# A change to a kernel

A Trainium2 kernel in raw Bass. Each change is traced through the code before it is run; then its result is given, and at the end why.

## The inputs

From the reference program:

~~~python
D_MODEL = 1024
BATCH = 1
SEQ = 512
DEPTH = 1
SSD_EXPAND = 2
D_INNER = SSD_EXPAND * D_MODEL
SSD_HEAD_DIM = 64
SSD_HEADS = D_INNER // SSD_HEAD_DIM
SSD_GROUPS = 8
SSD_STATE = 128
SSD_CONV = 5
SSD_CHUNK = 128
CONV_DIM = D_INNER + 2 * SSD_GROUPS * SSD_STATE
ATTN_HEAD_DIM = 64
ATTN_Q_HEADS = D_MODEL // ATTN_HEAD_DIM
ATTN_KV_HEADS = 4
ATTN_WIDTH = ATTN_Q_HEADS * ATTN_HEAD_DIM
KV_WIDTH = ATTN_KV_HEADS * ATTN_HEAD_DIM
WINDOW = 128
BLOCK = 128
N_BUCKETS = 32
MAX_DISTANCE = 128
D_FF = 4 * D_MODEL
EPS = 1e-6
IN_SPLITS = (D_INNER, CONV_DIM, 2 * SSD_HEADS, ATTN_WIDTH, KV_WIDTH, KV_WIDTH, 2 * D_MODEL)
N_IN = sum(IN_SPLITS)
N_MEM = 256
MIX_WIDTH = D_MODEL
M_HEADS = 4
M_WIDTH = MIX_WIDTH // 2
M_DV = M_WIDTH // M_HEADS
M_DK = M_DV // 2
CONV_K = 4
CHUNK = 64
F_BIAS_LO = 3.0
F_BIAS_HI = 6.0
A_HEADS = 4
A_DV = 128
A_WIDTH = A_HEADS * A_DV
Q_LORA = 256
KV_LORA = 128
NOPE_DIM = 128
ROPE_DIM = 64
A_QK = NOPE_DIM + ROPE_DIM
ROPE_THETA = 10000.0
X_HEADS = 4
def setup_inputs(seed=0):
    out = dict(first_inputs(seed))
    for name, value in second_inputs(seed + 1).items():
        if name != "x":
            out[name + "_2"] = value
    return out
def setup_inputs(seed=0):
    import zlib
    import numpy as np
    out = dict(_drawn_inputs(seed))
    spreads = {}
    factors = {'d_skip': 2.787,
     'attn_sink': 8.0,
     'norm_mix_g_2': 4.614,
     'conv_b_2': 7.895,
     'b_igate_2': 64.0,
     'm_out_g_2': 8.0,
     'cq_norm_g_2': 8.0,
     'ckv_norm_g_2': 6.325,
     'qk_norm_q_2': 8.0,
     'qk_norm_k_2': 8.0,
     'a_out_g_2': 7.409,
     'norm_x_g_2': 8.0,
     'norm_mem_g_2': 8.0,
     'xq_norm_g_2': 8.0,
     'xk_norm_g_2': 8.0,
     'norm_ffn_g_2': 4.51}
    for name, (base, spread) in spreads.items():
        noise = np.random.default_rng([zlib.crc32(name.encode()), seed]).standard_normal(out[name].shape)
        drawn = base * np.exp(spread * noise) if base else spread * noise
        out[name] = __import__('jax').numpy.asarray(drawn.astype(out[name].dtype))
    for name, factor in factors.items():
        out[name] = (out[name] * factor).astype(out[name].dtype)
    return out
~~~

## The kernel

This version passes the check below. Parts that the changes do not touch are left out, as marked.

~~~python
from contextlib import ExitStack
import numpy as np
import concourse.bass as bass
from concourse import mybir
F32 = mybir.dt.float32
F32R = mybir.dt.float32r
I32 = mybir.dt.int32
ALU = mybir.AluOpType
ACT = mybir.ActivationFunctionType
AX = mybir.AxisListType
P = 128
S = 512
T = S // P
# ... lines 14 to 17 left out
D_INNER, GROUPS, STATE, HEADS, HD = 2048, 8, 128, 32, 64
R = HEADS // GROUPS
# ... lines 20 to 33 left out
A_HEADS, NOPE, ROPE, A_DV = 4, 128, 64, 128
A_QK = NOPE + ROPE
# ... lines 36 to 40 left out
def build_program(nc, io, out):
    ctx = ExitStack()
    with ctx:
# ... lines 44 to 66 left out
        with nc.sbuf_tensor("a_free_hi", [P, 16, S], F32) as a_free_hi, nc.sbuf_tensor("a_free_lo", [P, 16, S], F32) as a_free_lo:
# ... lines 68 to 73 left out
        arena = sb("arena", [P, ARENA])
# ... lines 75 to 126 left out
        column("qn", io["qk_norm_q_2"][:, 0:NOPE], 1)
        column("kn", io["qk_norm_k_2"][:, 0:NOPE], 1)
# ... lines 129 to 161 left out
        def cols_pe(pe, first, last, bank):
            for i in range(first, last):
                n = col_tile_rows(i)
                mm = pe.transpose(bank[:, (i - first) * P:(i - first) * P + n], col_in[0:n, i, :], ident[0:n, 0:n])
            mm.then_inc(col_turned, 1)
        def cols_act(act, first, last, bank):
            act.wait_ge(col_turned, 1 if first == 0 else 2)
            for i in range(first, last):
                n = col_tile_rows(i)
                act.activation(cols[:, i * P:i * P + n], bank[:, (i - first) * P:(i - first) * P + n], ACT.Copy)
# ... lines 172 to 179 left out
        class Linear:
            made = []
            panels = blocks = 0
            def __init__(self, n, kb, w, offs, src):
                self.n, self.kb, self.w, self.offs, self.src = n, kb, w, offs, src
                self.parts = 1
# ... lines 186 to 203 left out
        def pair(c0, c1, width):
            L = Linear(1, DB, 2 * width, [j * P for j in range(2 * width // P)],
                       lambda i: [w_in[:, :, c:c + width] for c in (c0, c1)])
            L.parts = 2
# ... lines 208 to 242 left out
        L_low.parts = 4
# ... lines 244 to 247 left out
        L_uq.parts = 3
        L_uq.pieces = [(0, 1, P, n * 64, 64, w[:, LOW_HEADS:M_HEADS]) for n, w in enumerate(qk_weights)]
        L_uq.pieces.append((P, 2, 768, 0, 768, rows_of(io["w_uq_2"][0])))
        L_gate_m = [Linear(1, DB, 256, [0, 128], column_panels(w_in2, 1024, 1))]
        L_ukv = Linear(1, 1, 1024, [0] * 2 * T, lambda i: rows_of(io["w_ukv_2"][0]))
        L_gate_m.append(Linear(1, DB, 256, [0, 128], column_panels(w_in2, 1280, 1)))
# ... lines 254 to 266 left out
        acc_free = sem("acc_free")
# ... lines 268 to 278 left out
        def landed_at(panel):
            return 16 * sum(L.parts * len([i for i in range(L.n) if L.p0 + i <= panel and (panel - L.p0 - i) % 2 == 0])
# ... lines 281 to 306 left out
        def pe_panel(pe, L, i, j0, X, koff=0, ntok=S, only=None, ready=None, ks=None):
# ... lines 308 to 314 left out
            for j, off in enumerate(L.offs):
                if only is not None and j != only:
# ... lines 317 to 371 left out
        def pe_panel_with_root(pe, L, i, at):
            pe_panel(pe, L, i, i, h_x, only=0)
            pe_panel(pe, L, i, i, h_x, only=1, ks=range(0, at))
            root_sum_pe(pe, 0)
            pe_panel(pe, L, i, i, h_x, only=1, ks=range(at, at + 2))
            root_row_pe(pe)
            pe_panel(pe, L, i, i, h_x, only=1, ks=range(at + 2, DB))
        def pe_panel_tokens(pe, L, i, j0, X, only=None, width=None, between=None, between_k=0):
            xh, xl = X
            slot = (L.p0 + j0) % 2
            width = width or L.w
            for j in range(T // 2):
                if only is not None and j != only:
                    continue
                blk = L.b0 + i * L.nb + j
                pe.wait_ge(acc_free, blk - 3)
                for t in range(2):
                    tok = slice((2 * j + t) * P, (2 * j + t + 1) * P)
                    for k in range(L.kb):
                        if t and between and k == between_k:
                            between()
                        if j == t == 0:
                            wait_quarter(pe, L, i, k)
                        wh, wl = (w[:, slot, k * width:(k + 1) * width] for w in (w_hi, w_lo))
                        for n, (a, b) in enumerate(((xh, wh), (xl, wh), (xh, wl))):
                            mm = pe.matmul(banks[blk % 4][:, t * width:(t + 1) * width], a[:, k, tok], b,
                                           start=(k == 0 and n == 0), stop=(k == L.kb - 1 and n == 2))
                mm.then_inc(acc_ready, 1)
# ... lines 400 to 418 left out
        h_x = (h_hi, h_lo)
# ... lines 420 to 423 left out
        def pe_to_features(pe, src, tiles, nb, ring=banks[4:8], ready=None, first=0):
            for b in range(first, nb):
# ... lines 426 to 434 left out
        def act_to_features(act, dst, d0, nb, gain, tiles, ring=banks[4:8], first=0):
            for b in range(first, nb):
# ... lines 437 to 439 left out
                scale = gain(b) if gain else 1.0
                act.activation(dst[0][:, d0 + b, 0:tiles * P], ring[b % len(ring)][:, 0:tiles * P], ACT.Copy,
                               scale=scale).then_inc(tp_hi, 1)
        def dve_to_features(dve, dst, d0, nb, gain, tiles, ring=banks[4:8], first=0):
            for b in range(first, nb):
# ... lines 445 to 448 left out
                hi = dst[0][:, d0 + b, 0:tiles * P].bitcast(F32)
                lo = dst[1][:, d0 + b, 0:tiles * P]
                if gain:
                    ins = dve.scalar_tensor_tensor(lo, src, gain(b), hi, ALU.mult, ALU.subtract)
# ... lines 453 to 485 left out
        NSQ, NACC = [A(8192, 512), A(8704, 512)], A(9216, 512)
# ... lines 487 to 500 left out
        def square_act(act, src):
# ... lines 502 to 509 left out
            dst = square_ring(n)[(b - 1) % 2] if b else NACC
            act.activation(dst, src, ACT.Square).then_inc(nx_sq, 1)
# ... lines 512 to 617 left out
        def unscaled_act(act, gain, ready, dst=h_x, slow=False):
            for b in range(DB):
                act.wait_ge(*ready(b))
                act.activation(dst[0][:, b, :], xT[:, b, :], ACT.Copy, scale=colv(gain, b)).then_inc(nx_hi, 1)
# ... lines 622 to 626 left out
            if gain in ("mix2", "norm_x"):
# ... lines 628 to 630 left out
        def unscaled_dve(dve, gain, b, dst=h_x, src=None):
# ... lines 632 to 634 left out
            dve.scalar_tensor_tensor(dst[1][:, b, :], src, colv(gain, b), dst[0][:, b, :].bitcast(F32), ALU.mult, ALU.subtract).then_inc(nx_lo, 1)
        def unscaled_sums_dve(dve, gain):
            for b in range(DB):
                square_dve(dve, b)
            unscaled_root_dve(dve, gain)
        def residual_dve(dve, L, dst, gain, beside=None):
            for b in range(DB + 1):
# ... lines 642 to 646 left out
                if b:
                    unscaled_dve(dve, gain, b - 1, dst)
                    square_dve(dve, b - 1)
            unscaled_root_dve(dve, gain)
        def unscaled_root_dve(dve, gain):
            if gain in ("mix2", "norm_x"):
                root_dve(dve)
                if gain == "mix2":
# ... lines 655 to 662 left out
        def post_act(act, n, gain):
            root_act(act)
            split_high_act(act, (L_mlp[0][0][0], L_u)[n], 1)
            for b in range(DB):
                act.wait_ge(nx_add, DB * n + b + 1)
                if b >= 2:
                    act.wait_ge(nx_lo, NORM_AT[gain] + b - 1)
# ... lines 670 to 673 left out
                act.activation(h_hi[:, b, :], xT[:, b, :], ACT.Copy, scale=colv(gain, b)).then_inc(nx_hi, 1)
# ... lines 675 to 677 left out
            if gain == "mix2":
# ... lines 679 to 681 left out
        def post_dve(dve, post_gain, gain):
            root_dve(dve)
            for b in range(DB + 2):
                if b < DB:
                    dve.scalar_tensor_tensor(YA[:, b, :], YA[:, b, :], colv(post_gain, b), NROW[:], ALU.mult, ALU.mult).then_inc(nx_post, 1)
                if b >= 2:
                    unscaled_dve(dve, gain, b - 2, src=SUM_BANK[b % 2][:] if b > 2 else None)
            unscaled_sums_dve(dve, gain)
# ... lines 690 to 695 left out
        def start_pe(pe):
# ... lines 697 to 708 left out
            for k in range(DB):
# ... lines 710 to 714 left out
                pe_pieces(pe, L_dt, h_x, range(k, k + 1))
# ... lines 716 to 735 left out
        def start_dve(dve):
# ... lines 737 to 743 left out
            dve_to_features(dve, h_x, 0, DB, gain_of("pre_mix"), T, START_RING)
# ... lines 745 to 785 left out
        def act_evac(act, L, dst):
            for b in range(L.n * L.nb):
                act.wait_ge(acc_ready, L.b0 + b + 1)
                act.activation(dst(b), acc(L, b), ACT.Copy).then_inc(acc_free, 1)
# ... lines 790 to 794 left out
        CHD = A(o, 256).rearrange("p (n d h) -> p n d h", n=T, d=2); o += 256
# ... lines 796 to 802 left out
        def dt_stage_pe(pe):
            pe_pieces(pe, L_ssd[0][0], h_x, range(0, 2))
# ... lines 805 to 811 left out
            pe_pieces(pe, L_ssd[0][0], h_x, range(2, DB))
            pe.wait_ge(cols_ready, 2)
            pe_pieces(pe, L_ssd[0][1], h_x, range(0, DB))
# ... lines 815 to 885 left out
        PB = [A(SSD_O, 3072).rearrange("p (b s) -> p b s", b=6), A(SSD_O + 3072, 3072).rearrange("p (b s) -> p b s", b=6)]
# ... lines 887 to 963 left out
        def conv_dve(dve, g, b):
            L, j = ssd_block(L_ssd[g], b)
            src, dst = acc(L, j), PB[g % 2][:, b, :]
# ... lines 967 to 969 left out
            for k in others:
                s = k - mid
                lo, hi = max(0, -s), S - max(0, s)
                ins = dve.scalar_tensor_tensor(dst[:, lo:hi], src[:, lo + s:hi + s], colv(f"conv_w{k}", conv_column(g, b)), dst[:, lo:hi],
# ... lines 974 to 977 left out
        def conv_act(act, g, b):
            L, j = ssd_block(L_ssd[g], b)
            dst = PB[g % 2][:, b, :]
            if b < 4:
                act.wait_ge(acc_free, L.b0 + j + 1)
                act.activation(dst, dst, ACT.Silu).then_inc(conv_done, 1)
# ... lines 984 to 1027 left out
        def states_dve(dve, g):
            for n in range(3):
# ... lines 1030 to 1037 left out
                kept = CHD[:, n, :, g * R:(g + 1) * R].unsqueeze(3).broadcast_to([P, 2, R, HD])
                d_h_f = "p d (h f) -> p d h f"
                dve_link(dve.tensor_tensor(both_states(n).rearrange(d_h_f, h=R), both_states(n - 1).rearrange(d_h_f, h=R), kept, ALU.mult))
# ... lines 1041 to 1086 left out
        def chunk_steps_pool(pool, g, c):
# ... lines 1088 to 1091 left out
            for dst, m, d in ((forward, m_le, 0), (backward, m_ge, 1)):
                pool.tensor_tensor(dst.rearrange(hl, h=R), masked(m), over(head_c(DTA, d, c, g), P), ALU.mult).then_inc(dm_part, 1)
# ... lines 1094 to 1135 left out
        def gnorm_act(act, g):
# ... lines 1137 to 1143 left out
            preload(act, ACT.Exp if g + 1 < GROUPS else ACT.Sigmoid)
# ... lines 1145 to 1160 left out
        def gate_act(act, L, b, dst, c0):
            act.wait_ge(acc_ready, L.b0 + b + 1)
            act.activation(dst, acc(L, b), ACT.Sigmoid, bias=colv("b_gate", c0 + b)).then_inc(acc_free, 1)
# ... lines 1164 to 1167 left out
        def attn_sigmoid_act(act, b):
            act.activation(ATTN_GATE[b], ATTN_GATE[b], ACT.Sigmoid, bias=colv("b_gate", DB + b)).then_inc(gate_made, 1)
# ... lines 1170 to 1173 left out
        def ssd_block_pe(pe, g, b, ks=None):
            if g == GROUPS:
                pe_panel(pe, L_gate_ssd, b // 2, b // 2, h_x, only=b % 2, ks=ks)
                return
            L, j = ssd_block(L_ssd[g], b)
            if b < 4:
                pe_panel(pe, L, 0, 0, h_x, only=j, ks=ks)
            else:
                pe_panel_tokens(pe, L, 0, 0, h_x, only=j)
        def ssd_stage_pe(pe):
# ... lines 1184 to 1186 left out
            for g in range(GROUPS):
# ... lines 1188 to 1193 left out
                for c in range(T):
                    for b in PE_BLOCKS[c]:
                        scores = lambda g=g, c=c: chunk_scores_pe(pe, g, c)
                        if b >= 4 and g + 1 < GROUPS:
                            L, j = ssd_block(L_ssd[g + 1], b)
                            pe_panel_tokens(pe, L, 0, 0, h_x, only=j, between=scores)
# ... lines 1200 to 1214 left out
        HIGH_BY_ACT = list(range(L_ssd[1][0].p0, L_gate_ssd.p0)) + [L_attn[1][0].p0, L_attn[1][1].p0] + [L_mlp[0][0][0].p0 + 1, L_u.p0 + 1] + [L.p0 for L in (L_va, L_low, L_vb, *L_gate_m)] + [L_out2.p0 + 2, L_out2.p0 + 3] + [L_kx.p0, L_qx.p0, L_qx.p0 + 1, L_vx.p0]
# ... lines 1216 to 1299 left out
        def ssd_out_pe(pe):
# ... lines 1301 to 1305 left out
            pe_panel(pe, L_attn[0][0], 0, 0, h_x, only=0)
# ... lines 1307 to 1495 left out
        def window_pe(pe):
            pe_panel(pe, L_attn[0][0], 0, 0, h_x, only=1)
            pe_linear(pe, L_attn[0][1], h_x)
            window_v_pe(pe, 0)
            hooks = {}
            def parts(u, L, b=0):
                for n in range(DB // PART):
                    hooks[u + n] = [lambda n=n: pe_panel(pe, L, 0, 0, h_x, only=b, ks=range(n * PART, (n + 1) * PART))]
            for g in range(1, KV_HEADS):
                u = UNITS * (g - 1)
                for b in range(2):
                    parts(u + AT_Q + b * DB // PART, L_attn[g][0], b)
                parts(u + AT_KV, L_attn[g][1])
                parts(u + AT_GATE, L_gate_attn[g - 1])
                hooks[u + AT_V].append(lambda g=g: window_v_pe(pe, g))
            for u, b in GATE_TAIL:
                parts(u, L_gate_attn[b])
# ... lines 1513 to 1746 left out
        def mix_pe(pe):
# ... lines 1748 to 1752 left out
            for i in range(L_o.n):
# ... lines 1754 to 1756 left out
                for j in range(2):
                    pe_panel(pe, L_o, i, i, a_x, only=j)
# ... lines 1759 to 1761 left out
        def x_turned_pe(pe, first):
            pe.wait_ge(x_loaded, 16)
            for b in (first, first + 1):
# ... lines 1765 to 1769 left out
        def mix_act(act):
# ... lines 1771 to 1779 left out
            for i, gains in enumerate((io["qk_norm_q_2"], io["qk_norm_k_2"])):
                act.dma_start(m_ge[:, i * ROPE:(i + 1) * ROPE], gains[0, NOPE:A_QK].partition_broadcast(P)).then_inc(gains_loaded, 16)
# ... lines 1782 to 1824 left out
        def mlp_pe(pe, k):
            for half in range(2):
                L1, L2 = L_mlp[k][half]
                if half:
                    pe_linear(pe, L1, h_x)
                else:
                    pe_panel_rows(pe, L1, 0, h_x, normed(("pre_mlp", "ffn")[k]), ready_high=normed_high(("pre_mlp", "ffn")[k]))
# ... lines 1832 to 1834 left out
                    with pe.Fori(0, L1.n // 2 - 1) as i:
                        for j in range(2):
                            pe_panel(pe, L1, i * 2 + (2 + j), j, h_x)
# ... lines 1838 to 1922 left out
        RING = [A(2048, 512), A(2560, 512)]
        EW = A(3072, 1280)
        ROW = [r[0:4, :] for r in (a_free_lo[:, 8, :], A(4352, 512), a_free_lo[:, 9, :], a_free_hi[:, 8, :])]
        DECAY_ROWS = A(4352, 512)
        GATE_PARTS = [A(9268 + 16 * i, 16).rearrange("p (t h) -> p t h", t=T) for i in range(7)]
        VM = A(4864, T * 5 * 129).rearrange("p (t h f) -> p t h f", t=T, h=5)
        OM = A(7444, 2048).rearrange("p (t f) -> p t f", t=T)
        CONV_IN = [a_free_hi[:, b, :] for b in (13, 14, 5, 6)]
# ... lines 1931 to 1950 left out
        TURNED = [A(o, 256).rearrange("p (h f) -> p h f", h=A_HEADS) for o in (4096, 9492)]
        QT = [flat(t, 0, 3)[:, 768 * i:768 * (i + 1)] for t in (a_free_hi, a_free_lo) for i in range(2)]
        RT = [A(3072 + 256 * t, 256) for t in range(T)]
# ... lines 1954 to 1956 left out
        VL = flat(a_free_lo, 11, 4).rearrange("p (h t f) -> p h t f", h=A_HEADS, t=T)
        QN, KN = a_free_hi[:, 4:8, :], a_free_lo[:, 4:8, :]
# ... lines 1959 to 1964 left out
        lt = {k: sem("lt_" + k) for k in ("ang", "sin", "table", "ss", "root", "inverse", "low", "kr", "red", "qn", "kn", "turn", "kept")}
# ... lines 1966 to 1988 left out
        def rope_tables_act(act):
            act.wait_ge(lt["ang"], 1)
            k, c = A(2176, 128), A(2304, 128)
            for dst, src, sign in ((SINM, k, -1.0), (SINP, k, 1.0), (COS, c, 1.0)):
                act.activation(dst.rearrange("p t f -> p (t f)"), src, ACT.Sin, scale=sign).then_inc(lt["sin"], 1)
        def rope_gains_pool(pool):
            pool.wait_ge(lt["sin"], 3)
            pool.wait_ge(gains_loaded, 32)
            for first, c_table, s_table in ((ROPE, AK, BK), (0, AQ, BQ)):
                g1, g2 = (m_ge[:, first + 32 * i:first + 32 * i + 32].unsqueeze(1).broadcast_to([P, T, 32]) for i in range(2))
                for dst, wave, gain in ((c_table[:, :, 0:32], COS, g1), (c_table[:, :, 32:64], COS, g2),
                                        (s_table[:, :, 0:32], SINM, g2), (s_table[:, :, 32:64], SINP, g1)):
                    pool.tensor_tensor(dst, wave, gain, ALU.mult).then_inc(lt["table"], 1)
# ... lines 2002 to 2011 left out
        def conv_dve2(dve):
# ... lines 2013 to 2015 left out
            for b in range(5):
                if b < 4:
                    dst, src = RING[b % 2], CONV_IN[b]
                    if b >= 2:
                        dve.wait_ge(sp_lo, b - 1)
                    dve_link(dve.tensor_scalar(dst, src, colv(f"conv2_w{CONV2 - 1}", b), colv("conv_b2", b), ALU.mult, ALU.add))
                    for k in range(CONV2 - 1):
# ... lines 2023 to 2027 left out
                        ins = dve.scalar_tensor_tensor(dst[:, sh:S], src[:, 0:S - sh], colv(f"conv2_w{k}", b), dst[:, sh:S], ALU.mult, ALU.add)
# ... lines 2029 to 2032 left out
                    dve.wait_ge(ml["uc"], b)
                    split_dve(dve, RING[(b - 1) % 2], b - 1)
        def conv_act2(act, b):
            act.wait_ge(ml["conv"], b + 1)
            act.activation(RING[b % 2], RING[b % 2], ACT.Silu).then_inc(ml["uc"], 1)
            act.wait_ge(ml["uc"], b + 1)
            split_act(act, RING[b % 2], b)
        def head_block(h):
            return L_low.b0 + T // 2 + h if h < LOW_HEADS else L_uq.b0
        def key_dve(dve, h):
            p0 = 64 * (h % 2)
            dve.wait_ge(acc_ready, head_block(h) + 1)
            dve.tensor_copy(KM[p0:p0 + 64, h // 2, :], banks[head_block(h) % 4][64:P, :]).then_inc(ml["km"], 1)
        def query_copy_act(act, h):
            p0 = 64 * (h % 2)
            act.wait_ge(acc_ready, head_block(h) + 1)
            act.wait_ge(ml["km"], h + 1)
            act.activation(QM[p0:p0 + 64, h // 2, :], banks[head_block(h) % 4][0:64, :], ACT.Copy).then_inc(acc_free, 1)
        def gates_dve(dve):
            r2, e, u, lnu, d1, m, lf = GATE_PARTS
            f = GATES[:, :, M_HEADS:2 * M_HEADS]
            key_dve(dve, 0)
            key_dve(dve, 1)
            dve.wait_ge(acc_free, L_low.b0 + T // 2)
            dve_link(dve.tensor_tensor(GATES, GATES, colv("if_bias", 0, 8).unsqueeze(1).broadcast_to([P, T, 2 * M_HEADS]), ALU.add))
            dve.scalar_tensor_tensor(r2, f, -1.0, f, ALU.mult, ALU.min).then_inc(ml["dve"], 1)
            key_dve(dve, 2)
            dve.wait_ge(ml["act"], 1)
            dve.tensor_scalar(u, e, 1.0, None, ALU.add).then_inc(ml["dve"], 1)
            dve.wait_ge(ml["dve"], 2)
# ... lines 2063 to 2077 stand in the diff
            r2, e, u, lnu = GATE_PARTS[0:4]
            query_copy_act(act, 0)
            query_copy_act(act, 1)
            act.wait_ge(ml["dve"], 1)
            act.activation(e, r2, ACT.Exp).then_inc(ml["act"], 1)
            query_copy_act(act, 2)
            act.wait_ge(ml["dve"], 2)
            act.activation(lnu, u, ACT.Ln).then_inc(ml["act"], 1)
        def tokens_act(act, L, i, dst, func=ACT.Copy, width=None, only=None):
            width = width or L.w
            for j in range(T // 2):
                if only is not None and j != only:
                    continue
                act.wait_ge(acc_ready, L.b0 + i * L.nb + j + 1)
                for t in range(2):
                    row = 2 * j + t
                    out_ = dst(row)
                    src = acc(L, i * L.nb + j)[:, t * width:(t + 1) * width]
                    if len(out_.shape) == 3:
                        src = src.rearrange("p (h f) -> p h f", h=out_.shape[1])
                    ins = act.activation(out_, src, func, scale=nstat[:, row:row + 1])
                ins.then_inc(acc_free, 1)
        def cq_act(act, j):
            tokens_act(act, L_cq, 0, lambda t: CQT[:, t, :], only=j)
        def ckv_act(act, j):
            tokens_act(act, L_low, 0, lambda t: CKT[:, t, :], width=LOW_W, only=j)
        def low_rank_squares_act(act, parts):
            unused = flat(a_free_hi, 4, 4)
            for c, n, src in parts:
                for t in range(T):
# ... lines 2108 to 2130 left out
        def q_block_act(act, i):
# ... lines 2132 to 2134 left out
            act.activation(QT[t][:, j * 384:(j + 1) * 384], bank, ACT.Copy)
# ... lines 2136 to 2138 left out
        def q_root_act(act, t):
            act.wait_ge(lt["red"], 2 * t + 2)
            c = 12 + 8 * t
            act.activation(lstat[:, c:c + 4], lstat[:, c:c + 4], ACT.Sqrt, scale=1.0 / NOPE, bias=eps_col)
            act.activation(lstat[:, c + 4:c + 8], lstat[:, c + 4:c + 8], ACT.Sqrt, scale=1.0 / ROPE, bias=eps_col).then_inc(lt["root"], 1)
        def q_sums_dve(dve, i):
# ... lines 2145 to 2148 left out
            dve.tensor_reduce(lstat[:, c:c + 2], sq[:, :, 0:NOPE], AX.X, ALU.add)
            dve.tensor_reduce(lstat[:, c + 4:c + 6], sq[:, :, NOPE:A_QK], AX.X, ALU.add).then_inc(lt["red"], 1)
        def q_norm_dve(dve, t):
            c = 12 + 8 * t
            q = QT[t].rearrange("p (h f) -> p h f", h=A_HEADS)
            dve.wait_ge(lt["root"], t + 2)
            dve_link(dve.reciprocal(lstat[:, c:c + 8], lstat[:, c:c + 8]))
            dve.tensor_tensor(q[:, :, 0:NOPE], q[:, :, 0:NOPE], lstat[:, c:c + 4].unsqueeze(2).broadcast_to([P, A_HEADS, NOPE]), ALU.mult)
            dve_link(dve.tensor_tensor(TURNED[0], q[:, :, NOPE:A_QK], lstat[:, c + 4:c + 8].unsqueeze(2).broadcast_to([P, A_HEADS, ROPE]), ALU.mult))
            tables = (w[:, t:t + 1, :].broadcast_to([P, A_HEADS, ROPE]) for w in (AQ, BQ))
            rotate_dve(dve, TURNED[0], TURNED[1], *tables, [RT[t].rearrange("p (h f) -> p h f", h=A_HEADS)]).then_inc(lt["qn"], 1)
        def k_block_act(act, i):
            t, j = i // 2, i % 2
            kv = acc(L_ukv, i).rearrange("p (h f) -> p h f", h=2)
            act.wait_ge(acc_ready, L_ukv.b0 + i + 1)
            act.activation(KT[t][:, j * 256:(j + 1) * 256].rearrange("p (h f) -> p h f", h=2), kv[:, :, 0:NOPE], ACT.Copy)
            act.activation(VL[:, 2 * j:2 * j + 2, t, :], kv[:, :, NOPE:256], ACT.Copy)
            act.wait_ge(lt["red"], 2 * T + max(i - 3, 0))
            act.activation(K_SQUARES[i % 4], kv[:, :, 0:NOPE], ACT.Square).then_inc(acc_free, 1)
        def k_sums_dve(dve, i):
            t, j = i // 2, i % 2
            c = 44 + 4 * t + 2 * j
            dve.wait_ge(acc_free, L_ukv.b0 + i + 1)
            dve.tensor_reduce(lstat[:, c:c + 2], K_SQUARES[i % 4], AX.X, ALU.add).then_inc(lt["red"], 1)
        def k_root_act(act):
            act.wait_ge(lt["red"], 4 * T)
            act.activation(lstat[:, 44:60], lstat[:, 44:60], ACT.Sqrt, scale=1.0 / NOPE, bias=eps_col).then_inc(lt["root"], 1)
        def k_norm_dve(dve):
            dve.wait_ge(lt["root"], T + 2)
            dve_link(dve.reciprocal(lstat[:, 44:60], lstat[:, 44:60]))
            for t in range(T):
                k = KT[t].rearrange("p (h f) -> p h f", h=A_HEADS)
                r = lstat[:, 44 + 4 * t:48 + 4 * t].unsqueeze(2).broadcast_to([P, A_HEADS, NOPE])
                dve.tensor_tensor(k, k, r, ALU.mult).then_inc(lt["kn"], 1)
        def turned_bank(f):
            return banks[4 + f % 4] if f < 6 else banks[(L_gate_m[1].b0 + f - 4) % 4]
        def turn_pe(pe, f):
            if f >= 6:
                pe.wait_ge(acc_free, L_gate_m[1].b0 + f - 7)
            elif f >= 4:
                pe.wait_ge(lt["kept"], f - 3)
            bank = turned_bank(f)
            if f < 4:
                pe.wait_ge(lt["qn"], f + 1)
                parts = [(h * P, QT[f][:, h * A_QK:h * A_QK + NOPE]) for h in range(A_HEADS)]
            elif f < 6:
                first = 2 * (f - 4)
                pe.wait_ge(lt["qn"], first + 2)
                parts = [(c * 256 + n * P, RT[first + n][:, c * P:(c + 1) * P]) for c in range(2) for n in range(2)]
            else:
                pe.wait_ge(lt["kn"], f - 5)
                parts = [(h * P, KT[f - 6][:, h * P:(h + 1) * P]) for h in range(A_HEADS)]
            for c, part in parts:
                mm = pe.transpose(bank[:, c:c + P], part, ident[:])
            mm.then_inc(lt["turn"], 1)
        def turned_act(act, f):
            act.wait_ge(lt["turn"], f + 1)
            bank = turned_bank(f)
            if 4 <= f < 6:
                first = 256 * (f - 4)
                act.activation(QR[:, :, first:first + 256], bank[:].rearrange("p (c s) -> p c s", c=2), ACT.Copy).then_inc(lt["kept"], 1)
            else:
                dst, gain, t = (QN, "qn", f) if f < 4 else (KN, "kn", f - 6)
                act.activation(dst[:, :, t * P:(t + 1) * P], bank[:].rearrange("p (h f) -> p h f", h=A_HEADS), ACT.Copy,
                               scale=colv(gain)).then_inc(lt["kept"], 1)
        def up_pe(pe, L, i, k0, width, first=0, c0=0):
            t, j = i // 2, i % 2
            blk = L.b0 + first + i
            tok = slice(t * P, (t + 1) * P)
            pe.wait_ge(acc_free, blk - 3)
            for k in range(L.kb):
                c = c0 + (2 * k + j) * width
                wh, wl = (w[:, L.p0 % 2, c:c + width] for w in (w_hi, w_lo))
                for n, (a, b) in enumerate(((a_hi, wh), (a_lo, wh), (a_hi, wl))):
                    mm = pe.matmul(banks[blk % 4][:, 0:width], a[:, k0 + k, tok], b, start=(k == 0 and n == 0), stop=(k == L.kb - 1 and n == 2))
            mm.then_inc(acc_ready, 1)
        def query_key_pe(pe, L, c, h):
            blk, slot = head_block(h), L.p0 % 2
            pe.wait_ge(acc_free, blk - 3)
            for n, (a, b) in enumerate(((w_hi, a_hi), (w_hi, a_lo), (w_lo, a_hi))):
                mm = pe.matmul(banks[blk % 4][:], a[:, slot, c:c + P], b[:, h, :], start=(n == 0), stop=(n == 2))
            mm.then_inc(acc_ready, 1)
        def mlstm_pe(pe):
            pe_panel_rows(pe, L_u, 0, h_x, normed("mix2"), ready_high=normed_high("mix2"))
            pe.wait_ge(*seam_kept(1))
            pe_panel_with_root(pe, L_u, 1, 4)
            pe_panel_tokens(pe, L_cq, 0, 0, h_x)
            pe_panel_tokens(pe, L_va, 0, 0, h_x)
            pe_panel_tokens(pe, L_low, 0, 0, h_x, width=LOW_W)
            pe.wait_ge(sp_lo, 4)
            for h in range(LOW_HEADS):
                query_key_pe(pe, L_low, QK0 + h * P, h)
            low = tp_n["pe"]
            def query_features_pe():
                pe.wait_ge(lt["low"], 1)
                pe_to_features(pe, CQT, T, 2, banks[4:6])
            pe_panel_tokens(pe, L_vb, 0, 0, h_x, only=0)
            pe_panel_tokens(pe, L_vb, 0, 0, h_x, only=1, between=query_features_pe, between_k=5)
            pe.wait_ge(split_ready, PIECES * (L_uq.p0 + 1))
            query_key_pe(pe, L_uq, 0, LOW_HEADS)
            pe.wait_ge(lt["low"], 2)
            pe_to_features(pe, CKT, T, 1, banks[6:7])
            pe.wait_ge(lt["kr"], 1)
            for t in range(T):
                mm = pe.transpose(banks[7][:, t * P:(t + 1) * P], KR2[:, t, :], ident[:])
            mm.then_inc(lt["kr"], 1)
            pe.wait_ge(tp_free, low + 2)
            for i in range(2 * T):
                up_pe(pe, L_uq, i, 8, 384, 1, P)
            pe.wait_ge(ml["dve"], 3)
            for bank, part in ((banks[5], GATE_PARTS[6]), (banks[6], GATES[:, :, 0:M_HEADS])):
                for t in range(T):
                    mm = pe.transpose(bank[0:M_HEADS, t * P:(t + 1) * P], part[:, t, :], ident[:])
            mm.then_inc(ml["rows"], 1)
            pe_panel_tokens(pe, L_gate_m[0], 0, 0, h_x)
            pe.wait_ge(split_ready, PIECES * (L_ukv.p0 + 1))
            pe.wait_ge(tp_free, low + 3)
# ... lines 2266 to 2286 stand in the diff
                    if h:
                        mlstm_num_pe(pe, h - 1, part)
                if h + 2 < M_HEADS:
                    mlstm_bc_pe(pe, h + 2)
        def mlstm_qk_pe(pe, h, part):
            pe.wait_ge(ml["padded"], h + 1)
            for bs in part:
                u = 4 * h + bs
                if u >= 2:
                    pe.wait_ge(ml["w"], u - 1)
                pe.matmul(QK_RING[u % 2][:, 0:S - bs * P], KM[:, h // 2, bs * P:(bs + 1) * P], Q_PADDED[:, h, bs * P:S],
                          start=True, stop=True).then_inc(ml["qk"], 1)
        def mlstm_num_pe(pe, h, part=range(T)):
            if h == 0 and part[0] == 0:
                pe.wait_ge(lt["kept"], 10)
            for bj in part:
                u = 4 * h + bj
                pe.wait_ge(ml["w"], u + 1)
                if h:
                    pe.wait_ge(ml["sq"], u - 3)
                for bs in range(bj + 1):
                    c = (bj - bs) * P
                    mm = pe.matmul(NUM[bj][:, 0:129], EWS[h % 3][bs][:, c:c + P], VM[:, bs, h + 1, :], start=(bs == 0), stop=(bs == bj))
                mm.then_inc(ml["num"], 1)
        def mlstm_bc_pe(pe, h):
            if h >= 2:
                pe.wait_ge(ml["exp"], 4 * (h - 1))
            elif h == 0:
                pe.wait_ge(lt["kept"], 4)
# ... lines 2316 to 2331 left out
        def mlstm_act(act):
# ... lines 2333 to 2336 left out
            cq_act(act, 1)
            split_high_act(act, L_low)
            conv_act2(act, 2)
            conv_act2(act, 3)
            for j in range(2):
                tokens_act(act, L_va, 0, lambda t: VM[:, t, 1:3, 0:128], only=j)
                if j == 0:
                    act.wait_ge(acc_free, L_cq.b0 + 2)
                    low_rank_squares_act(act, [(0, 256, CQT)])
            split_high_act(act, L_vb)
            ckv_act(act, 0)
            ckv_act(act, 1)
            gates_act(act)
            low_rank_squares_act(act, [(4, 128, CKT[:, :, 0:128]), (8, 64, CKT[:, :, 128:192])])
            low_rank_root_act(act)
            tokens_act(act, L_vb, 0, lambda t: VM[:, t, 3:5, 0:128], only=0)
            low_rank_scale_act(act)
            act_to_features(act, a_x, 8, 2, lambda b: colv("cq", b), T, banks[4:6])
            tokens_act(act, L_vb, 0, lambda t: VM[:, t, 3:5, 0:128], only=1)
            query_copy_act(act, LOW_HEADS)
            act_to_features(act, a_x, 10, 1, lambda b: colv("ckv"), T, banks[6:7])
            act.wait_ge(lt["kr"], 2)
            act.activation(KR, banks[7][:], ACT.Copy)
            split_high_act(act, L_gate_m[0])
            for i in range(2 * T):
                q_block_act(act, i)
                if i >= 3 and i % 2:
                    q_root_act(act, (i - 3) // 2)
            q_root_act(act, T - 1)
# ... lines 2366 to 2387 stand in the diff
                if h + 2 < M_HEADS:
                    mlstm_exp_act(act, h + 2)
                mlstm_squares_act(act, h)
        def mlstm_squares_act(act, h):
            for bj in range(T):
                u = 4 * h + bj
                act.wait_ge(ml["out"], u + 1)
                act.activation(a_free_lo[:, h, bj * P:(bj + 1) * P], NUM[bj][:, 0:128], ACT.Square, scale=HEAD_INVERSE[h % 2][:, bj:bj + 1],
                               accum_out=lstat[:, u:u + 1]).then_inc(ml["sq"], 1)
        def mlstm_dve(dve):
            ones_v = VM[:, :, :, 128:129]
            dve.memset(ones_v, 1.0)
            conv_dve2(dve)
            gates_dve(dve)
            low_rank_dve(dve)
            dve_to_features(dve, a_x, 8, 2, lambda b: colv("cq", b), T, banks[4:6])
            key_dve(dve, LOW_HEADS)
            dve_to_features(dve, a_x, 10, 1, lambda b: colv("ckv"), T, banks[6:7])
            for i in range(2 * T):
                q_sums_dve(dve, i)
# ... lines 2408 to 2416 stand in the diff
            for h in range(M_HEADS):
                if h + 1 < M_HEADS:
                    mlstm_arg_dve(dve, h + 1)
                for bs in range(T):
                    u = 4 * h + bs
                    n = S - bs * P
                    E = EWS[h % 3][bs]
                    dve.wait_ge(ml["exp"], u + 1)
                    dve.wait_ge(ml["qk"], u + 1)
                    dve.scalar_tensor_tensor(E, QK_RING[u % 2][:, 0:n], M_DK ** -0.5, E, ALU.mult, ALU.mult).then_inc(ml["w"], 1)
                if h:
                    mlstm_out_dve(dve, h - 1)
        def mlstm_out_dve(dve, h):
            total, size, inverse = HEAD_TOTAL, HEAD_SIZE, HEAD_INVERSE[h % 2]
            dve.wait_ge(ml["num"], 4 * h + T)
            for bj in range(T):
                ins = dve.tensor_copy(total[:, bj:bj + 1], NUM[bj][:, 128:129])
            dve_link(ins)
            dve_link(dve.scalar_tensor_tensor(size, total, -1.0, total, ALU.mult, ALU.max))
            dve_link(dve.tensor_tensor(size, size, NCOL[:, :, h], ALU.max))
            if h >= 2:
                dve.wait_ge(ml["sq"], 4 * (h - 1))
            dve_link(dve.reciprocal(inverse, size))
            for bj in range(T):
                gated = OM[:, bj, h * P:(h + 1) * P]
                dve.scalar_tensor_tensor(gated, NUM[bj][:, 0:128], inverse[:, bj:bj + 1], gated, ALU.mult, ALU.mult).then_inc(ml["out"], 1)
        def heads_root_act(act):
            act.drain().then_inc(ml["ss"], 1)
            act.wait_ge(ml["ss"], 1)
# ... lines 2446 to 2450 left out
        def heads_scale_act(act, h):
# ... lines 2452 to 2454 left out
            for bj in range(T):
                ins = act.activation(OM[:, bj, sl], OM[:, bj, sl], ACT.Copy, scale=rstd[:, 4 * h + bj:4 * h + bj + 1])
            ins.then_inc(ml["head"], 1)
        def latent_units():
            units = []
            for h in range(A_HEADS):
                rows = slice(64 * (h % 2), 64 * (h % 2) + 64)
                for n in range(T):
                    nk = (n + 1) * P
                    sl = slice(n * P, (n + 1) * P)
                    units.append(dict(q=[(QN[:, h, sl], KN[:, h, 0:nk]), (QR[rows, h // 2, sl], KR[rows, 0:nk])], n=nk,
                                      bias=cmask[:, (3 - n) * P:S], scale=A_QK ** -0.5, low=3e38, sink=None, loaded=None,
# ... lines 2467 to 2470 left out
        def latent_pe(pe):
            first = tp_n["pe"]
            hooks = {HEAD_AT["turn"] + h: [lambda h=h: pe_to_features(pe, OM, T, h + 1, OM_RING, counted(ml["head"], 0), first=h)] for h in range(4)}
# ... lines 2474 to 2476 left out
            pe.wait_ge(tp_free, first + 4)
            for b in range(4):
                pe_panel(pe, L_out2, b // 2, b // 2, a_x, only=b % 2, ks=range(0, 4))
# ... lines 2480 to 2482 left out
        def latent_act(act):
            gain = gain_of("m_out")
# ... lines 2485 to 2488 left out
            for h in range(4):
                hooks.setdefault(HEAD_AT["scale"] + h, []).append(lambda h=h: heads_scale_act(act, h))
                hooks.setdefault(HEAD_AT["hi"] + h, []).append(lambda h=h: act_to_features(act, a_x, 0, h + 1, gain, T, OM_RING, first=h))
# ... lines 2492 to 2494 left out
        def latent_dve(dve):
            gain = gain_of("m_out")
# ... lines 2497 to 2499 left out
            for h in range(4):
                hooks.setdefault(HEAD_AT["lo"] + h, []).append(lambda h=h: dve_to_features(dve, a_x, 0, h + 1, gain, T, OM_RING, first=h))
# ... lines 2502 to 2529 left out
        def memory_pool(pool):
            memory = MEMB.rearrange("p (b s) -> p b s", b=DB)
            pool.wait_ge(mem_loaded, 16 * 3)
            pool.wait_ge(acc_ready, L_gate_m[1].b0 + 2)
            parts = [slice(2 * i, 2 * i + 2) for i in range(4)]
            for k in parts:
                pool.tensor_tensor(h_hi[:, k, 0:N_MEM], memory[:, k], one[:].unsqueeze(2).broadcast_to([P, 2, N_MEM]), ALU.mult).then_inc(mem_hi, 1)
            for i, k in enumerate(parts):
# ... lines 2538 to 2550 left out
        xk_red, xk_root, xk_scaled, xk_turned, xk_kept = (sem("xk_" + n) for n in ("red", "root", "scaled", "turned", "kept"))
        xq_red, xq_root, xq_scaled, xq_turned, xq_kept = (sem("xq_" + n) for n in ("red", "root", "scaled", "turned", "kept"))
# ... lines 2553 to 2557 left out
        def cross_pe(pe):
            for b in range(4):
                pe_panel(pe, L_out2, b // 2, b // 2, a_x, only=b % 2, ks=range(4, DB), ready=counted(tp_free, tp_n["pe"] - 4 - 4))
# ... lines 2561 to 2566 left out
            pe_panel_tokens(pe, L_qx, 0, 0, a_upper_x, only=0, between=lambda: root_row_pe(pe))
            pe_panel_tokens(pe, L_qx, 0, 0, a_upper_x, only=1)
# ... lines 2569 to 2574 left out
            pe_panel_tokens(pe, L_qx, 1, 1, a_upper_x, only=0)
            pe_panel_tokens(pe, L_qx, 1, 1, a_upper_x, only=1, between=lambda: cross_turn_pe(pe, 0))
# ... lines 2577 to 2582 left out
            for h in range(X_HEADS - 1):
                hooks.setdefault(T * h + 9, []).append(lambda h=h: pe_to_features(pe, XO, T, h + 1, X_RING, lambda b: (at_out, base + T * (b + 1)), first=h))
# ... lines 2585 to 2589 left out
            pe_to_features(pe, XO, T, 4, X_RING, lambda b: (at_out, base + T * (b + 1)), first=X_HEADS - 1)
# ... lines 2591 to 2593 left out
        def out_part_pe(pe, j, ks, turned):
            pe.wait_ge(tp_free, turned + ks[-1] + 1)
            pe_panel(pe, L_ox, 0, 0, a_x, only=j, ks=ks)
# ... lines 2597 to 2649 left out
        def cross_act(act):
# ... lines 2651 to 2678 left out
            hooks = {T * h + 10: [lambda h=h: act_to_features(act, a_x, 0, h + 1, None, T, X_RING, first=h)] for h in range(X_HEADS - 1)}
# ... lines 2680 to 2682 left out
            act_to_features(act, a_x, 0, 4, None, T, X_RING, first=X_HEADS - 1)
# ... lines 2684 to 2690 left out
        def cross_dve(dve):
# ... lines 2692 to 2710 left out
            hooks = {T * h + 10: [lambda h=h: dve_to_features(dve, a_x, 0, h + 1, None, T, X_RING, first=h)] for h in range(X_HEADS - 1)}
# ... lines 2712 to 2714 left out
            dve_to_features(dve, a_x, 0, 4, None, T, X_RING, first=X_HEADS - 1)
# ... lines 2716 to 2726 left out
        def _(sp):
            cols_sync(sp, first_cols, first_cols_loaded)
            for L in Linear.made:
# ... lines 2730 to 2734 left out
                def load(i, j0):
# ... lines 2736 to 2739 left out
                    dst = raw[:, slot, 0:L.kb * L.w].rearrange("p (k n) -> p k n", k=L.kb)
# ... lines 2741 to 2744 left out
                    elif L.parts == 1:
                        sp.dma_start(dst, L.src(i)).then_inc(raw_landed[slot], 16)
                    else:
                        for half, src in enumerate(L.src(i)):
                            n = L.w // 2
                            sp.dma_start(dst[:, :, half * n:(half + 1) * n], src).then_inc(raw_landed[slot], 16)
# ... lines 2751 to 2759 left out
        def _(pool):
# ... lines 2761 to 2792 left out
            def split(idx, slot, size, landed, free):
# ... lines 2794 to 2814 left out
                first = idx if isinstance(idx, int) else L.p0 + 2
                high = idx - sum(p < first for p in HIGH_BY_ACT)
                half = 2 * sum(p < first for p in EARLY_HALF)
# ... lines 2818 to 2848 left out
        def _(act):
# ... lines 2850 to 2858 left out
            act_to_features(act, h_x, 0, DB, gain_of("pre_mix"), T, START_RING)
# ... lines 2860 to 2876 left out
        def _(dve):
# ... lines 2878 to 2892 left out
            residual_dve(dve, L_ox, h_x, "ffn")
# ... lines 2894 to 2937 left out
~~~

## The check

Each version is built for the chip and then run in the instruction-level simulator with its race detector on. The run must end, and the outputs must be finite and agree with the reference within bounds. A version can fail by a data race, a semaphore race, a deadlock, NaN or inf, wrong values, a read of memory that it has not written, or a refusal by the build. The simulator fills memory that was never written with NaN and refuses most reads of bytes that still belong to an earlier tile.

## Change 1, to the kernel above

~~~diff
--- before.py
+++ after.py
@@ -2063,15 +2063,23 @@
             dve.wait_ge(ml["act"], 2)
             softplus_tail(dve, e, u, lnu, d1, m, e)
             dve.scalar_tensor_tensor(lf, f, 0.0, e, ALU.min, ALU.subtract).then_inc(ml["dve"], 1)
-        def gate_rows_dve(dve):
+        def rows_sums_dve(dve):
             r2, r3, r4, r5 = ROW
             dve_link(dve.memset(DECAY_ROWS, 0.0))
             dve.wait_ge(ml["rows_in"], 1)
             zero = cmask[0:4, 0:1].broadcast_to([4, S])
             dve_link(dve.tensor_tensor_scan(r4, r5, zero, 0.0, ALU.add, ALU.add))
+        def rows_rest_dve(dve):
+            r2, r3, r4, r5 = ROW
             dve_link(dve.tensor_tensor(r2, r2, r4, ALU.subtract))
+            k_sums_dve(dve, 2)
+            k_sums_dve(dve, 3)
             dve_link(dve.tensor_tensor_scan(r3, r2, r2, 0.0, ALU.max, ALU.max))
+            k_sums_dve(dve, 4)
+            k_sums_dve(dve, 5)
             dve_link(dve.tensor_tensor(r5, r4, r3, ALU.add))
+            k_sums_dve(dve, 6)
+            k_sums_dve(dve, 7)
             dve_link(dve.tensor_scalar(r3, r3, -1.0, None, ALU.mult))
             dve.drain().then_inc(ml["dve"], 1)
         def gates_act(act):
@@ -2266,21 +2274,22 @@
             for i in range(2 * T):
                 up_pe(pe, L_ukv, i, 10, 512)
             pe.wait_ge(ml["rows_in"], 1)
-            for f in range(6):
+            pe_panel_tokens(pe, L_gate_m[1], 0, 0, h_x, only=0)
+            for f in range(4):
                 turn_pe(pe, f)
-            pe_panel_tokens(pe, L_gate_m[1], 0, 0, h_x, only=0)
-            pe.wait_ge(lt["kept"], 6)
+            pe_panel_tokens(pe, L_gate_m[1], 0, 0, h_x, only=1)
+            pe.wait_ge(lt["kept"], 3)
             pe.wait_ge(ml["dve"], 4)
             for r, c in ((0, 0), (3, 16)):
                 for t in range(T):
                     mm = pe.transpose(banks[6][:, c + t * 4:c + t * 4 + 4], ROW[r][:, t * P:(t + 1) * P], ident[0:4, 0:4])
             mm.then_inc(ml["pe"], 1)
             mlstm_bc_pe(pe, 0)
-            pe_panel_tokens(pe, L_gate_m[1], 0, 0, h_x, only=1)
+            for f in range(4, 10):
+                turn_pe(pe, f)
             pe.wait_ge(ml["act"], 3)
-            for f in range(6, 10):
-                turn_pe(pe, f)
             mlstm_bc_pe(pe, 1)
+            pe.wait_ge(lt["kept"], 6)
             for h in range(M_HEADS):
                 for part in (range(0, 2), range(2, T)):
                     mlstm_qk_pe(pe, h, part)
@@ -2366,22 +2375,24 @@
             act.wait_ge(ml["rows"], 1)
             act.activation(ROW[3], banks[5][0:4, :], ACT.Copy)
             act.activation(ROW[0], banks[6][0:4, :], ACT.Copy).then_inc(ml["rows_in"], 1)
-            tokens_act(act, L_gate_m[0], 0, lambda t: OM[:, t, 0:256], ACT.Sigmoid)
+            tokens_act(act, L_gate_m[0], 0, lambda t: OM[:, t, 0:256])
             split_high_act(act, L_gate_m[1])
             for i in range(2 * T):
                 k_block_act(act, i)
-            for f in range(6):
+            k_root_act(act)
+            act.wait_ge(acc_free, L_gate_m[0].b0 + 2)
+            act.activation(OM[:, :, 0:256], OM[:, :, 0:256], ACT.Sigmoid)
+            tokens_act(act, L_gate_m[1], 0, lambda t: OM[:, t, 256:512], ACT.Sigmoid, only=0)
+            for f in range(4):
                 turned_act(act, f)
-            k_root_act(act)
-            tokens_act(act, L_gate_m[1], 0, lambda t: OM[:, t, 256:512], ACT.Sigmoid, only=0)
+            tokens_act(act, L_gate_m[1], 0, lambda t: OM[:, t, 256:512], ACT.Sigmoid, only=1)
             preload(act, ACT.Exp)
             act.wait_ge(ml["pe"], 1)
             act.activation(GCOL, banks[6][:, 0:16].rearrange("p (t h) -> p t h", t=T), ACT.Copy)
             act.activation(NCOL, banks[6][:, 16:32].rearrange("p (t h) -> p t h", t=T), ACT.Exp, scale=-1.0).then_inc(ml["act"], 1)
             act.wait_ge(ml["act"], 3)
             mlstm_exp_act(act, 0)
-            tokens_act(act, L_gate_m[1], 0, lambda t: OM[:, t, 256:512], ACT.Sigmoid, only=1)
-            for f in range(6, 10):
+            for f in range(4, 10):
                 turned_act(act, f)
             mlstm_exp_act(act, 1)
             for h in range(M_HEADS - 1):
@@ -2408,9 +2419,10 @@
                 if i >= 3 and i % 2:
                     q_norm_dve(dve, (i - 3) // 2)
             q_norm_dve(dve, T - 1)
-            for i in range(2 * T):
-                k_sums_dve(dve, i)
-            gate_rows_dve(dve)
+            rows_sums_dve(dve)
+            k_sums_dve(dve, 0)
+            k_sums_dve(dve, 1)
+            rows_rest_dve(dve)
             k_norm_dve(dve)
             dve_link(dve.tensor_scalar(MMASK, m_gt[:].bitcast(F32), NEG, None, ALU.mult))
             mlstm_arg_dve(dve, 0)
~~~

### Trace

1. The hunks, in order.
 - DVE row work: `gate_rows_dve` becomes `rows_sums_dve` and `rows_rest_dve`, with `k_sums_dve` 2..7 between the links. It touches `ROW`, `DECAY_ROWS`, `K_SQUARES`, `lstat`, `lt["red"]`, `ml["dve"]`.
 - PE: both halves of `L_gate_m[1]` move before the row transposes. Turns 4 and 5 move behind `mlstm_bc_pe(pe, 0)`. The `kept` wait falls from 6 to 3, and `kept` 6 is awaited before the head loop.
 - ACT: gate 0 is copied and gets its Sigmoid in place later. `k_root_act` comes before every `turned_act`. Turns 4 and 5 are kept after `mlstm_exp_act(act, 0)`.
 - DVE caller: rows sums, `k_sums_dve` 0 and 1, then the rest.

2. DVE counts. After the q part `lt["red"]` is 2T = 8. `k_block_act` i=0..3 waits for 8, i=4 for 9, i=7 for 12. `k_sums_dve(0)` raises it to 9 and `k_sums_dve(7)` to 16. The order 0,1 | 2,3 | 4,5 | 6,7 keeps the ring of four in step. Each sum waits for `acc_free` at `L_ukv.b0 + i + 1`, which the Square of that block raises. `k_root_act` waits for 4*T = 16, which is met exactly.

3. Can DVE block PE and ACT in a circle? `rows_sums_dve` waits for `rows_in`, raised by ACT before the gate copy. That needs `ml["rows"]`, which PE raises after `ml["dve"]` 3, and DVE issued that in `gates_dve`. The k sums need the `L_ukv` blocks, which PE makes before `rows_in` is awaited, and ACT's Squares of them. After them the drain raises `ml["dve"]` to 4, the value PE awaits. This chain has no cycle.

4. Row arithmetic. The sequence r4, r2, r3, r5, -r3 is unchanged, and each producer is under `dve_link`. `DECAY_ROWS`, columns 4352..4863, is now cleared while ACT may write `K_SQUARES`. `K_SQUARES` is defined in left-out lines, so its distance from `ROW[1]` and `ROW[2]` cannot be shown.

5. Gate 0. Copy with the scale `nstat`, then Sigmoid with scale 1, gives sigmoid(scale*x), as before. The in-place read waits for `acc_free` at `L_gate_m[0].b0 + 2`, which the last copy of the second block raises, so the write is complete. Source and destination are both SBUF and of shape [128, 4, 256], legal for ScalarE.

6. OM and its neighbours. `OM` covers 7444..9491, and row 3 starts at 8980. `GATE_PARTS` at 9268..9379 lies inside row 3, columns 288..399. Does the earlier `only=1` write hit a live gate part? `GATE_PARTS[6]` is last read by the transposes that raise `ml["rows"]`, and ACT awaits that count before its row copies. That overlap is ordered.

7. PSUM banks for the turns. With G = `L_gate_m[1].b0`, gate blocks use banks G%4 and (G+1)%4. Turns 0..3 use banks 4..7. Turn 6 uses (G+2)%4 and waits for `acc_free` G-1, turn 7 (G+3)%4 and G, turn 8 G%4 and G+1, turn 9 (G+1)%4 and G+2. Each wait matches the last user, and ACT now frees both gate blocks before exp 0.

8. Banks 4..6. The row transposes write bank 6, whose last reader is `turned_act` f=2, giving `kept` 3. Turns 4 and 5 reuse banks 4 and 5 behind `kept` 1 and 2. `mlstm_bc_pe(0)` waits for `kept` 4. Its bank is left out, but `kept` 4 is the release of bank 7. The head loop starts after `kept` 6, which covers banks 4 and 5 if `QK_RING` is there.

9. Deadlock around the new order. ACT runs turned 0..3, gate `only=1`, the wait for `ml["pe"]` 1, exp 0, then turned 4. PE gives turn 0..3, gate 1, `ml["pe"]` and bc 0 without needing `kept` 5 or 6. Turns 6..9 need `lt["kn"]`, for which DVE needs `lt["root"]` T+2, now raised early. No printed wait closes a circle.

10. Moved reads of SBUF. Turns 4 and 5 read `RT[first + n]`, where `RT` is `A(3072 + 256 * t, 256)` for t=0..3, columns 3072..4095. `EW = A(3072, 1280)` covers 3072..4351, all of `RT` and `TURNED[0]`. Its width is 512+384+256+128 = 1280, exactly one head's four exponent tiles, so it is one slot of `EWS[h % 3]`.

11. What kept EW and RT apart? Before the change, PE issued turns 4 and 5, then waited for `kept` 6, and only then raised `ml["pe"]` and ran bc 0. ACT's exp 0 came behind `ml["pe"]` 1, so any write of head 0 followed the reads of `RT`. Now `ml["pe"]` and bc 0 precede turns 4 and 5 on PE. After `ml["act"]` 3 and bc 0, ACT may write head 0's tiles while PE still reads `RT`. The wait for `kept` 6 stands before the head loop on PE and holds neither ACT nor DVE back.

12. Is head 0's slot `EW`? The definition of `EWS` and the waits inside `mlstm_exp_act` are left out. `mlstm_squares_act` writes `a_free_lo[:, h, ...]` while other slots live, so that region is unlikely for a slot. If `EW` is slot 0, the reads in turn 4 and the exp writes have no order. If it is slot 2, its first write comes after `mlstm_exp_act(act, 1)` on ACT, behind `turned_act` 4 and 5, and is safe.

13. A second lost order. `k_norm_dve` waits for `lt["root"]` T+2. That used to follow `turned_act` 0..5 on ACT, so the DVE writes of `MMASK` behind it came after all reads of `QT` and `RT`. `k_root_act` now precedes them all. The place of `MMASK` is left out, so this is a further possible overlap, not a proven one.

14. Pool. `memory_pool` waits for `acc_ready` G+2, then writes `h_hi`. The last gate matmuls raise that value and no later printed PE step of this stage reads `h_x`, so the earlier moment is harmless.

15. Weighing. Counts, banks and gate arithmetic hold. The riskiest access is the late read of `RT` in turns 4 and 5 against the head-0 exponent tiles, since `EW` overlays `RT` and no printed line orders them. It depends on which slot `EW` is, with `MMASK` and `K_SQUARES` as smaller doubts. The forecast leans to a data race, with a pass close behind.

Verdict before the run: it fails with a data race (chance of passing: 47 in 100).

### Result

The version failed with a data race.

~~~text
RaceCondition: Single-core race (core 0)
WRITE(arena) without proper synchronization with prior op READ(arena) which is PE instruction #6447, but this WRITE is only synchronized with PE instructions through #6446.
Prior Instruction I-15752 :  PE Matmult wait:S[lt_qn]>=2 out=[dt.float32@bank4_set:[[512, 128], [1, 128]]] in=[dt.float32@ident_set:[[128, 128], [1, 128]], dt.float32@arena_set+3072:[[10240, 128], [1, 128]]] start_tensor_calc=True stop_tensor_calc=True is_transpose=True tile_size=(128, 128) tile_position=(0, 0) 
Current Instruction I-4602 : ACT Activation wait:S[ms_arg]>=1 out=[dt.float32@arena_set+3072:[[10240, 128], [1, 128]]] in=[dt.float32@a_free_lo_set+4096:[[8192, 128], [1, 128]], dt.float32@small_set+72:[[128, 128], [1, 1]], 1, 0] func=ActivationFunctionType.Exp 
~~~

## Trying a fix

Steps 10 to 12 found this fault: `I-4602` is the head-0 `Exp` into `EW`, column 3072, and PE #6447, waiting for `lt_qn` 2, is turn 4's first transpose out of `RT[0]`. The repair must put all `RT` reads ahead of `ml["pe"]`, which ACT already awaits.

~~~diff
--- before.py
+++ after.py
@@ -2279,4 +2279,6 @@
                 turn_pe(pe, f)
             pe_panel_tokens(pe, L_gate_m[1], 0, 0, h_x, only=1)
+            for f in range(4, 6):
+                turn_pe(pe, f)
             pe.wait_ge(lt["kept"], 3)
             pe.wait_ge(ml["dve"], 4)
@@ -2286,5 +2288,5 @@
             mm.then_inc(ml["pe"], 1)
             mlstm_bc_pe(pe, 0)
-            for f in range(4, 10):
+            for f in range(6, 10):
                 turn_pe(pe, f)
             pe.wait_ge(ml["act"], 3)
~~~

Turns 4 and 5 now precede the row transposes, so `ml["pe"]` 1 covers every `RT` read before ACT's exponentials. They need only `kept` 1 and 2 and `lt["qn"]` 4, all reached without `ml["pe"]`, so no circle forms. Banks 4 and 5 then stay full until `kept` 6, which precedes the head loop. The new risk is a left-out bank of `mlstm_bc_pe`; its waits suggest banks 7 and 6. A hidden race at another moved access remains possible. Chance of passing: 85 in 100.

The patched version passed the check.

The run confirms that turns 4 and 5 ahead of the row transposes cure the race (the patched version was not run on a chip). Against "must put all `RT` reads ahead of `ml["pe"]`": an ACT wait for `lt["turn"]` 6 before `mlstm_exp_act(act, 0)` could serve too (not run). The patch gives up that part of the change, whose turns could run behind bc 0. Banks 7 and 6 for `mlstm_bc_pe` were a guess.

## Why change 1 failed

The rule comes from the message: a write must be ordered after the prior read of the same bytes. Before the change, two orders, among others, held the head-0 exponentials behind both `RT` turns: on PE the turns stood ahead of the row transposes that raise `ml["pe"]`, and on ACT `turned_act` 4 and 5, which wait for `lt["turn"]` 5 and 6, stood ahead of `mlstm_exp_act(act, 0)`. The change removed both. The patch restores the first without PE's old wait for `lt["kept"]` 6 there. The Trainium skill's architecture overview calls unsynced concurrent access to one memory a real hazard, so a chip could transpose exponentials instead of rotated queries (not run).

The trace in hindsight. Step 11 decided it: `ml["pe"]` and bc 0 now precede turns 4 and 5, and the PE wait for `kept` 6 before the head loop does not hold ACT's head-0 exponentials back.

Step 11 is false where it says that this wait "holds neither ACT nor DVE back": DVE's products into the `EWS` tiles wait for `ml["qk"]`, which PE raises only after it.

Another false part is in step 1: "both halves of `L_gate_m[1]` move before the row transposes". The `only=0` half already stood before them; it moved ahead of the turns, and only `only=1` crossed the row transposes.

Steps 10 and 12 rested on `EWS`, which is left out; the message shows an Exp writing at 3072 with no order against turn 4, so the unordered case holds. Step 4 (`K_SQUARES` against `DECAY_ROWS`) and step 13 (`MMASK`) rested on left-out places. The patched version keeps both of the change's orders there and passed, so the simulator met no race in them.

To carry over. When a reorder moves reads of an overlaid buffer behind a semaphore that used to release its next writer, check that the next write is still ordered after those reads, directly or through another semaphore; a wait on the reader's engine alone does not do it.
